# A change to a kernel

A Trainium2 kernel in Tile. Each change is traced through the code before it is run; then its result is given, and at the end why.

## The inputs

From the reference program:

~~~python
D_MODEL = 1024
BATCH = 1
SEQ = 512
DEPTH = 2
HEAD_DIM = 64
N_HEADS = D_MODEL // HEAD_DIM
SB_HEADS = N_HEADS // 2
NSA_HEADS = N_HEADS - SB_HEADS
NSA_KV_GROUPS = 2
FOX_HEADS = N_HEADS
CMP_LEN = 32
CMP_STRIDE = 16
SEL_LEN = 64
SEL_TOP = 16
WINDOW = 512
N_BRANCH = 3
Q_BLOCK = 128
ROPE_THETA = 500000.0
ROT_DIM = HEAD_DIM // 4
D_FF = 256 * ((8 * D_MODEL // 3 + 255) // 256)
CONV_WIDTH = 3
NORM_EPS = 1e-6
N_EVEN = (DEPTH + 1) // 2
N_ODD = DEPTH // 2
SB_W = SB_HEADS * HEAD_DIM
NSA_QW = NSA_HEADS * HEAD_DIM
NSA_KVW = NSA_KV_GROUPS * HEAD_DIM
EVEN_SPLITS = (SB_W, SB_W, SB_W, NSA_QW) + (NSA_KVW,) * 6 + (NSA_HEADS * N_BRANCH,)
EVEN_IN = sum(EVEN_SPLITS)
FOX_W = FOX_HEADS * HEAD_DIM
ODD_SPLITS = (FOX_W, FOX_W, FOX_W, FOX_HEADS)
ODD_IN = sum(ODD_SPLITS)
kernel_name = 'hybrid_stickbreak_nsa_fox_convffn'
_drawn_inputs = setup_inputs
def setup_inputs(seed: int = 0) -> dict:
    key = jax.random.key(seed)
    k = jax.random.split(key, 17)
    def nrm(kk, shape, scale):
        return jax.random.normal(kk, shape, jnp.float32) * scale
    d = D_MODEL
    lc = CMP_LEN * HEAD_DIM
    return {
        'x': nrm(k[0], (BATCH, SEQ, d), 1.0),
        'attn_norm': 1.0 + nrm(k[1], (DEPTH, d), 0.02),
        'ffn_norm': 1.0 + nrm(k[2], (DEPTH, d), 0.02),
        'ev_w_in': nrm(k[3], (N_EVEN, d, EVEN_IN), d ** -0.5),
        'ev_cmp_pos_k': nrm(k[4], (N_EVEN, CMP_LEN, HEAD_DIM), 0.2),
        'ev_cmp_pos_v': nrm(k[5], (N_EVEN, CMP_LEN, HEAD_DIM), 0.2),
        'ev_cmp_w_k': nrm(k[6], (N_EVEN, lc, HEAD_DIM), lc ** -0.5),
        'ev_cmp_w_v': nrm(k[7], (N_EVEN, lc, HEAD_DIM), lc ** -0.5),
        'ev_w_out': nrm(k[8], (N_EVEN, SB_W + NSA_QW, d), (SB_W + NSA_QW) ** -0.5),
        'od_w_in': nrm(k[9], (N_ODD, d, ODD_IN), d ** -0.5),
        'od_b_f': 2.0 + nrm(k[10], (N_ODD, FOX_HEADS), 0.5),
        'od_w_out': nrm(k[11], (N_ODD, FOX_W, d), FOX_W ** -0.5),
        'ffn_w_in': nrm(k[12], (DEPTH, d, 2 * D_FF), d ** -0.5),
        'ffn_conv_w': nrm(k[13], (DEPTH, CONV_WIDTH, D_FF), CONV_WIDTH ** -0.5),
        'ffn_conv_b': nrm(k[14], (DEPTH, D_FF), 0.02),
        'ffn_w_out': nrm(k[15], (DEPTH, D_FF, d), D_FF ** -0.5),
        'final_norm': 1.0 + nrm(k[16], (d,), 0.02),
    }
def setup_inputs(seed=0):
    import zlib
    import numpy as np
    out = dict(_drawn_inputs(seed))
    spreads = {}
    factors = {'attn_norm': 3.165,
     'ffn_norm': 2.782,
     'ev_cmp_pos_k': 8.0,
     'ffn_conv_b': 4.187,
     'final_norm': 2.864}
    for name, (base, spread) in spreads.items():
        noise = np.random.default_rng([zlib.crc32(name.encode()), seed]).standard_normal(out[name].shape)
        drawn = base * np.exp(spread * noise) if base else spread * noise
        out[name] = jnp.asarray(drawn.astype(out[name].dtype))
    for name, factor in factors.items():
        out[name] = (out[name] * factor).astype(out[name].dtype)
    return out
~~~

## The kernel

This version passes the check below. Parts that the changes do not touch are left out, as marked.

~~~python
import math
from contextlib import ExitStack
import numpy as np
import concourse.bass as bass
import concourse.tile as tile
from concourse import mybir
from concourse._compat import with_exitstack
F32 = mybir.dt.float32
F32R = mybir.dt.float32r
BF = mybir.dt.bfloat16
AF = mybir.ActivationFunctionType
ALU = mybir.AluOpType
AX = mybir.AxisListType
PSUM = bass.MemoryType.PSUM
P = 128
SEQ = 512
D = 1024
NK = D // P
NF = 22
NB = SEQ // P
NEG = -1.0e30
EPS = 1e-6
POFF = {0: 0, 1: 512, 3: 896, 2: 1024}
EOFF = [0, 128, 384, 768]
# ... lines 25 to 43 stand in the diff
    pe, act, dve, pool, sp = nc.tensor, nc.scalar, nc.vector, nc.gpsimd, nc.sync
    EP = ctx.enter_context
    cp = EP(tc.tile_pool(name="cp", bufs=1))
    xp = EP(tc.tile_pool(name="xp", bufs=1))
    wp = EP(tc.tile_pool(name="wp", bufs=2))
    pp = EP(tc.tile_pool(name="pp", bufs=2, space=PSUM))
    def mm(out, l, r, st, sp_):
        pe.matmul(out, l, r, start=st, stop=sp_)
    def table(last=None):
        if last is None:
            return act.preload_act_table_set("natural_log_exp_and_others").ins
        with tc.issue_after(last):
# ... lines 56 to 58 left out
    X = [xp.tile([P, SEQ], F32, name=f"x{c}") for c in range(NK)]
    XH = [xp.tile([P, SEQ], F32R, name=f"xh{c}") for c in range(NK)]
    XL = [xp.tile([P, SEQ], F32R, name=f"xl{c}") for c in range(NK)]
    ng = cp.tile([P, 5, NK], F32, name="ng")
    sp.dma_start(ng, A["ng"])
    for c in range(NK):
        sp.dma_start(X[c], A["x"][c])
    ident = cp.tile([P, P], F32, name="ident")
    identb = cp.tile([P, P], BF, name="identb")
    trib = cp.tile([P, P], BF, name="trib")
    mk = cp.tile([P, SEQ], F32, name="mk")
    ones = cp.tile([P, P], F32, name="ones")
    sp.dma_start(ident, A["ident"])
    sp.dma_start(mk, A["mk"])
    tri32 = wp.tile([P, P], F32, tag="tri32", bufs=1, name="tri32")
    sp.dma_start(tri32, A["tri"])
    sp.dma_start(ones, A["ones"])
    pool.tensor_copy(identb, ident)
    pool.tensor_copy(trib, tri32)
    conv = cp.tile([P, 2, NF, 4], F32, name="conv")
    sp.dma_start(conv, A["conv"])
    rstd = cp.tile([P, SEQ], F32, name="rstd")
    rtok = cp.tile([P, NB], F32, name="rtok")
    acc = cp.tile([P, SEQ], F32, name="acc")
    def weights(src, shape):
        w = wp.tile(shape, F32, tag="wraw", bufs=3, name="wraw")
        sp.dma_start(w, src)
        h = wp.tile(shape, F32R, tag="whi", bufs=2, name="whi")
        l = wp.tile(shape, F32R, tag="wlo", bufs=2, name="wlo")
        act.copy(h, w)
        dve.tensor_sub(l, w, h.bitcast(F32))
# ... lines 90 to 120 stand in the diff
        if c == 0:
            pool.tensor_copy(acc, sq)
        else:
            pool.tensor_add(acc, acc, sq)
        if not (final or hold):
            scale_x(c, layer)
    def scale_x(c, layer):
        g = ng[:, layer, c:c + 1]
        act.activation(XH[c], X[c], AF.Copy, scale=g)
        dve.scalar_tensor_tensor(XL[c], X[c], g, XH[c].bitcast(F32), op0=ALU.mult, op1=ALU.subtract)
    def feed_late(m, layer):
        feed(m, layer, hold=m >= NK - 2)
        if m == NK - 1:
            scale_x(NK - 2, layer)
            scale_x(NK - 1, layer)
    def inv_sqrt(r, ss, n):
        t = wp.tile([P, SEQ], F32, tag="sq", bufs=2, name="rs_t")
        u = wp.tile([P, SEQ], F32, tag="sq", bufs=2, name="rs_u")
        t, u = t[:, :n], u[:, :n]
        dve.tensor_scalar(t, ss, 1.0 / D, EPS, op0=ALU.mult, op1=ALU.add)
        act.activation(u, t, AF.Ln)
        act.activation(r, u, AF.Exp, scale=-0.5)
        dve.tensor_mul(u, r, r)
# ... lines 144 to 154 stand in the diff
    for c in range(NK):
        feed(c, 0)
    def split_q(qp, qf, name, rows=(0, 64)):
        qh = qp.tile([P, SEQ], F32R, tag="st_h", bufs=1, name="st_h")
        ql = qp.tile([P, SEQ], F32R, tag="st_l", bufs=1, name="st_l")
        act.copy(qh, qf)
        dve.tensor_sub(ql, qf, qh.bitcast(F32))
        q = qp.tile([P, 2, SEQ], F32R, tag="q2", bufs=2, name=name)
        for hd in range(2):
            for d0, s in ((rows[hd], qh), (64 - rows[hd], ql)):
                sp.dma_start(q[d0:d0 + 64, hd].bitcast(F32), s[hd * 64:hd * 64 + 64].bitcast(F32))
        return q
    def split_k(qp, kf, tag, bufs):
        kh = qp.tile([P, SEQ], F32R, tag="st_h", bufs=1, name="st_h")
        kl = qp.tile([P, SEQ], F32R, tag=tag + "l", bufs=bufs, name=tag + "l")
        act.copy(kh, kf)
        dve.tensor_sub(kl, kf, kh.bitcast(F32))
        k2 = qp.tile([P, 2, SEQ], F32R, tag=tag, bufs=bufs, name=tag)
        for hd in range(2):
            for d0 in (0, 64):
                sp.dma_start(k2[d0:d0 + 64, hd].bitcast(F32), kh[hd * 64:hd * 64 + 64].bitcast(F32))
        return k2, kl
    def evac(qp, ps, scale):
        f = qp.tile([P, SEQ], F32, tag="qf", bufs=2, name="qf")
        if scale == 1.0:
            dve.tensor_mul(f, ps, rstd)
        else:
            dve.scalar_tensor_tensor(f, ps, scale, rstd, op0=ALU.mult, op1=ALU.mult)
        return f
    def put_v(vt, h0, nh, tb, ps, c0):
        src = ps[:, c0:c0 + nh * 64].rearrange("p (h d) -> p h d", d=64)
        r = rtok[:, tb:tb + 1]
        act.activation(vt[:, h0:h0 + nh, tb, 0:64], src, AF.Copy, scale=r)
        dve.scalar_tensor_tensor(vt[:, h0:h0 + nh, tb, 64:128], src, r,
                                 vt[:, h0:h0 + nh, tb, 0:64].bitcast(F32),
                                 op0=ALU.mult, op1=ALU.subtract)
    def scores(ps, i, q, hd, k2, kl, kd, more=None):
        w = P * (i + 1)
        t = slice(i * P, i * P + P)
        r0 = 64 * kd
        mm(ps[:, 0:w], q[:, hd, t], k2[:, kd, 0:w], True, False)
# ... lines 196 to 218 stand in the diff
        act.copy(tmp[a:a + 64], o[b:b + 64])
        dve.tensor_add(of[a:a + 64], o[a:a + 64], tmp[a:a + 64])
# ... lines 221 to 286 stand in the diff
            ap = es.enter_context(tc.tile_pool(name="ap0", bufs=2))
            c0 = es.enter_context(tc.tile_pool(name="c0", bufs=1))
            rc = c0.tile([P, SEQ], F32, name="rc")
            rs = c0.tile([P, SEQ], F32, name="rs")
            sp.dma_start(rc, A["ropec"])
            sp.dma_start(rs, A["ropes"])
            OH = [c0.tile([P, SEQ], F32R, name=f"oh{c}") for c in range(NK - 2)] + XH[NK - 2:]
            OL = [c0.tile([P, SEQ], F32R, name=f"ol{c}") for c in range(NK - 2)] + XL[NK - 2:]
            gates = c0.tile([P, NB, 24], F32, name="gates")
            gate = c0.tile([P, 3, 8, NB], F32, name="gate")
            Q, K, VT = {}, {}, {}
            def rope(f):
                s = ap.tile([P, SEQ], F32, tag="lt", bufs=2, name="swp")
# ... lines 300 to 303 left out
                u = ap.tile([P, SEQ], F32, tag="lt", bufs=2, name="rp")
# ... lines 305 to 307 left out
            def q_use(key, rp):
                def use(ps):
                    f = evac(qp, ps, 0.125)
                    if rp:
                        rope(f)
                    Q[key] = (split_q(qp, f, "q2", (64 * (key[1] // 2),) * 2 if rp else (0, 64)), f)
                return use
            def k_use(key, rp, tag, bufs):
                def use(ps):
                    f = evac(qp, ps, 1.0)
                    if rp:
                        rope(f)
                    K[key] = split_k(qp, f, tag, bufs)
                return use
            def v_use(key, nh):
                vt = ap.tile([P, nh, NB, P], F32R, tag="vt", bufs=2, name="vt")
                VT[key] = vt
                def use(tb, ps):
                    put_v(vt, 0, nh, tb, ps, 0)
                    if key == "n":
                        act.activation(gates[:, tb], ps[:, 256:280], AF.Exp, scale=nrt[:, tb:tb + 1])
                return use
            U = A["wu0"]
# ... lines 331 to 354 stand in the diff
                    f = evac(qp, ps, 1.0)
                    t2 = ap.tile([P, 2, SEQ], F32, tag="e", bufs=2, name="t2")
                    for g in range(2):
                        sp.dma_start(t2[0:64, g], f[g * 64:g * 64 + 64])
                        sp.dma_start(t2[64:128, g, 0:SEQ - 1], f[g * 64:g * 64 + 64, 1:SEQ])
                    pt = c0.tile([P, 16], F32, name="pos" + key)
                    sp.dma_start(pt, A["pos" + key])
                    wc = ap.tile([P, 16, 64], F32, tag="ph", bufs=2, name="wc")
                    sp.dma_start(wc, A["wc" + key])
                    gt = ap.tile([P, 16, 2, 31], F32, tag="pl", bufs=2, name="gt")
                    for g in range(2):
                        for half in range(2):
                            v = t2[:, g, half * 16:half * 16 + 496]
# ... lines 368 to 374 stand in the diff
                            mm(ps2[0:64, 0:62], wc[:, lp], gg, lp == 0, lp == 15)
                        else:
                            mm(ps2[0:62, 0:64], gg, wc[:, lp], lp == 0, lp == 15)
                    if key == "k":
                        kc = c0.tile([64, 2, 31], F32, name="kc")
                        dve.tensor_copy(kc.rearrange("p g c -> p (g c)"), ps2[0:64, 0:62])
# ... lines 381 to 386 left out
                        sp.dma_start(tab, A["ctab"])
# ... lines 388 to 390 left out
                        bd = c0.tile([P, 2, 2, 32], F32, name="bd")
                        pool.memset(bd, 0.0)
                        for g in range(2):
                            for hh in range(2):
                                sp.dma_start(bd[hh * 64:hh * 64 + 64, g, hh, 0:31], kc[:, g])
                        T2["bd"] = bd
                    else:
                        vc = c0.tile([64, 64], F32, name="vc")
                        dve.tensor_copy(vc[0:62], ps2[0:62, 0:64])
                        vz = c0.tile([64, 2, 2, P], F32, name="vz")
                        pool.memset(vz, 0.0)
                        for g in range(2):
                            for hh in range(2):
                                sp.dma_start(vz[hh * 32:hh * 32 + 31, g, hh, 0:64], vc[g * 31:g * 31 + 31])
                        T2["vz"] = vz
                return use
            def make_gates():
                g = gates.rearrange("p t c -> p (t c)")
                dve.tensor_scalar(g, g, 1.0, None, op0=ALU.add)
                dve.reciprocal(g, g)
                dve.tensor_copy(gate.rearrange("p b h t -> p t h b"),
                                gates.rearrange("p t (h b) -> p t h b", b=3))
            cm = c0.tile([P, NB, 32], F32, name="cm")
# ... lines 414 to 512 stand in the diff
            qp = es.enter_context(tc.tile_pool(name="qp1", bufs=2))
            ap = es.enter_context(tc.tile_pool(name="ap1", bufs=2))
            c1 = es.enter_context(tc.tile_pool(name="c1", bufs=1))
            OH = [c1.tile([P, SEQ], F32R, name=f"oh{c}") for c in range(NK - 2)] + XH[NK - 2:]
            OL = [c1.tile([P, SEQ], F32R, name=f"ol{c}") for c in range(NK - 2)] + XL[NK - 2:]
            bf = c1.tile([P, 16], F32, name="bf")
            sp.dma_start(bf, A["bf"])
            sel32 = c1.tile([P, 16], F32, name="sel32")
            sp.dma_start(sel32, A["sel"])
            sel = c1.tile([P, 16, P], F32R, name="sel")
            pool.tensor_copy(sel, sel32.unsqueeze(2).to_broadcast([P, 16, P]))
            lf = c1.tile([P, NB, P], F32, name="lf")
            pool.memset(lf, 0.0)
            ch = c1.tile([P, SEQ], F32R, name="ch")
            uo = c1.tile([P, SEQ], F32, name="uo")
            sp.dma_start(uo, A["uo"])
            Q, K, VT = {}, {}, {}
            U = A["wu1"]
            def q_use(key):
                def use(ps):
                    Q[key] = split_q(qp, evac(qp, ps, 0.125), "q2")
                return use
            def k_use(key):
                def use(ps):
                    K[key] = split_k(qp, evac(qp, ps, 1.0), "k2", 2)
                return use
            def v_use(g):
                vt = ap.tile([P, 4, NB, P], F32R, tag="vt", bufs=2, name="vt")
                VT[g] = vt
                def use(tb, ps):
                    if g == 0:
                        y = c1.tile([P, 16], F32, name="fy")
                        ab = c1.tile([P, 16], F32, name="fab")
                        dve.scalar_tensor_tensor(y, ps[:, 256:272], rtok[:, tb:tb + 1], bf, op0=ALU.mult, op1=ALU.add)
                        act.activation(ab, y, AF.Abs)
                        act.activation(ab, ab, AF.Exp, scale=-1.0)
                        act.activation(ab, ab, AF.Ln, bias=1.0)
                        dve.tensor_scalar(y, y, 0.0, None, op0=ALU.min)
                        dve.tensor_sub(lf[:, tb, 0:16], y, ab)
                        dve.tensor_copy(lf[:, tb, 32:48], lf[:, tb, 0:16])
                    put_v(vt, 0, 4, tb, ps, 0)
                return use
            def wv(g):
# ... lines 556 to 596 stand in the diff
    for c in range(NK):
        dve.scalar_tensor_tensor(X[c], X[c], ng[:, 4, c:c + 1], rstd, op0=ALU.mult, op1=ALU.mult)
        sp.dma_start(A["out"][c], X[c])
def _units(w):
# ... lines 601 to 605 left out
def _consts():
    f = np.float32
    inv = (f(500000.0) ** (-(np.arange(8, dtype=f) * f(2.0) / f(16)))).astype(f)
    def rope(pos):
        ang = (pos.astype(f)[:, None] * inv[None, :]).astype(f)
        c, s = np.cos(ang).astype(f), np.sin(ang).astype(f)
        C = np.ones((64, len(pos)), f)
        S = np.zeros((64, len(pos)), f)
        C[0:8], C[8:16] = c.T, c.T
        S[0:8], S[8:16] = -s.T, s.T
        return C, S
    C, S = rope(np.arange(SEQ))
# ... lines 618 to 622 left out
    sel = np.zeros((P, 16), f)
    sel[np.arange(16), np.arange(16)] = -1.0
    sel[np.arange(16) + 32, np.arange(16)] = -1.0
    return dict(
        ident=np.eye(P, dtype=f),
        tri=np.where(q[None, :] < q[:, None], 0.0, NEG).astype(f),
        mk=np.concatenate([np.zeros((P, 384), f), np.where(q[None, :] <= q[:, None], 0.0, NEG).astype(f)], 1),
# ... lines 630 to 635 left out
def layout(inp):
# ... lines 637 to 643 left out
    sq, sk, sv, nq, kc, vc, ksl, vsl, kwn, vwn, g = [w[:, o[n]:o[n + 1]] for n in range(11)]
# ... lines 645 to 648 left out
    for n, key in (("k", "ev_cmp_pos_k"), ("v", "ev_cmp_pos_v")):
# ... lines 650 to 666 left out
def kernel(**inputs):
# ... lines 668 to 671 left out
    A = {n: nc.dram_tensor(n, a.shape, mybir.dt.from_np(a.dtype), kind="ExternalInput").ap() for n, a in arrays.items()}
    A["out"] = nc.dram_tensor("out", (NK, P, SEQ), F32, kind="ExternalOutput").ap()
# ... lines 674 to 677 left out
~~~

## The check

Each version is built for the chip and then run in the instruction-level simulator with its race detector on. The run must end, and the outputs must be finite and agree with the reference within bounds. A version can fail by a data race, a semaphore race, a deadlock, NaN or inf, wrong values, a read of memory that it has not written, or a refusal by the build. The simulator fills memory that was never written with NaN and refuses most reads of bytes that still belong to an earlier tile. Tile gives a tile its slot at its first write; tiles of one tag take their slots in the order in which the code first writes them, while other ready work may be reordered; a deadlock over slots is found when the kernel is built. The race detector takes semaphore waits and drains, with what follows from them, as order. Queue order serves between TensorE's matmuls and transposes, except in the row-tile case below; on another engine it does not order a compute instruction's write after an earlier compute instruction's read, whatever the distance. It also counts as data races, when nothing orders them, two engines on one PSUM bank and 32-partition quadrant, reads included; two matmuls from different row tiles of one tiling mode into one bank and quadrant; and two Pool instructions in which different Q7 cores both read or both write the same 16 partitions, the cores being counted from each operand's start partition. A wait on an engine's compute instruction covers its earlier compute instructions. Most reads of SBUF or PSUM bytes last written under another tensor's name are refused, padding included.

## Change 1, to the kernel above

~~~diff
--- before.py
+++ after.py
@@ -25,19 +25,50 @@
 G0 = [0, 256, 512]
 L0V = [256, 256, 280]
 L1V = [272, 256, 256, 256]
-def drive(*gens):
-    items = [[g, n, 0] for g, n in gens]
-    while items:
-        items.sort(key=lambda t: t[2] / t[1])
-        it = items[0]
-        try:
-            next(it[0])
-            it[2] += 1
-        except StopIteration:
-            items.remove(it)
-def chain(*gs):
-    for g in gs:
-        yield from g
+class Fill:
+    def __init__(self):
+        self.q = []
+    def add(self, *gens):
+        self.q.extend([g, False] for g in gens)
+    def _start(self, n):
+        for it in self.q[:n]:
+            if not it[1]:
+                it[1] = True
+                next(it[0])
+    def step(self, n):
+        while n > 0 and self.q:
+            self._start(2)
+            try:
+                next(self.q[0][0])
+                n -= 1
+            except StopIteration:
+                self.q.pop(0)
+    def all(self):
+        while self.q:
+            self.step(1)
+def pipeline(heads, fill, steps):
+    prev = None
+    for n, h in enumerate(list(heads) + [None]):
+        seq = []
+        for i in range(NB):
+            if h is not None:
+                seq.append(lambda i=i: h.S(i))
+            if prev is not None and i < 3:
+                seq.append(lambda i=i: prev.T(i))
+        if h is not None:
+            seq.append(h.N)
+        if prev is not None:
+            seq.append(lambda: prev.V(0))
+            seq.append(lambda: prev.V(1))
+            seq.append(prev.O)
+        f = steps(n)
+        done = 0
+        for m, a in enumerate(seq):
+            a()
+            want = f * (m + 1) // len(seq)
+            fill.step(want - done)
+            done = want
+        prev = h
 @with_exitstack
 def trunk(ctx, tc, A):
     nc = tc.nc
@@ -90,31 +121,31 @@
         return h, l
     def unit(src, use):
         h, l = weights(src, [P, NK, P])
-        ps = pp.tile([P, SEQ], F32, tag="mm", bufs=3, name="mm")
         yield
+        ps = pp.tile([P, SEQ], F32, tag="mm", bufs=2, name="mm")
         for k in range(NK):
             mm(ps, h[:, k], XH[k], k == 0, False)
             mm(ps, l[:, k], XH[k], False, False)
             mm(ps, h[:, k], XL[k], False, k == NK - 1)
+            if k == NK - 1:
+                use(ps)
             yield
-        use(ps)
-        yield
     def vgroup(srcs, n, use):
         ws = [weights(s, [P, NK // 2, n]) for s in srcs]
         yield
         for tb in range(NB):
             t = slice(tb * P, tb * P + P)
-            ps = pp.tile([P, SEQ], F32, tag="mm", bufs=3, name="mm")
+            ps = pp.tile([P, SEQ], F32, tag="mm", bufs=2, name="mm")
             for k in range(NK):
                 h, l = ws[k // 4]
                 o = ps[:, 0:n]
                 mm(o, XH[k][:, t], h[:, k % 4], k == 0, False)
                 mm(o, XH[k][:, t], l[:, k % 4], False, False)
                 mm(o, XL[k][:, t], h[:, k % 4], False, k == NK - 1)
-                if k % 4 == 3:
+                if k == NK - 1:
+                    use(tb, ps)
+                if k % 2 == 1:
                     yield
-            use(tb, ps)
-            yield
     def feed(c, layer, final=False, hold=False):
         sq = wp.tile([P, SEQ], F32, tag="sq", bufs=2, name="sq")
         act.activation(sq, X[c], AF.Square)
@@ -144,11 +175,11 @@
         dve.scalar_tensor_tensor(u, t, -0.5, u, op0=ALU.mult, op1=ALU.mult)
         dve.scalar_tensor_tensor(r, u, 1.5, r, op0=ALU.add, op1=ALU.mult)
     def norm_stats(tok):
-        ps = pp.tile([P, SEQ], F32, tag="mm", bufs=3, name="mm")
+        ps = pp.tile([P, SEQ], F32, tag="mm", bufs=2, name="mm")
         mm(ps, ones, acc, True, True)
         inv_sqrt(rstd, ps, SEQ)
         if tok:
-            ps2 = pp.tile([P, SEQ], F32, tag="mm", bufs=3, name="mm")
+            ps2 = pp.tile([P, SEQ], F32, tag="mm", bufs=2, name="mm")
             for tb in range(NB):
                 mm(ps2[:, tb:tb + 1], acc[:, tb * P:tb * P + P], ones[:, 0:1], True, True)
             inv_sqrt(rtok, ps2[:, :NB], NB)
@@ -196,23 +227,83 @@
         mm(ps[:, 0:w], q[r0:r0 + 64, hd, t], kl[r0:r0 + 64, 0:w], False, more is None)
         if more is not None:
             more(ps, w, i)
-    def pv(ap, e, vt, vh, o, first, last):
-        ph = ap.tile([P, 1280], F32R, tag="ph", bufs=2, name="ph")
-        pl = ap.tile([P, 1280], F32R, tag="pl", bufs=2, name="pl")
-        for grp, (g0, g1) in (((0,), (0, 512)), ((1, 3), (512, 1024)), ((2,), (1024, 1280))):
+    class Head:
+        def __init__(self, ap, q, hd, k, kd, vt, vh, get_o, first, last, more=None, gate=None, done=None):
+            self.__dict__.update(locals())
+            self.started = False
+        def start(self):
+            if self.started:
+                return
+            self.started = True
+            for n in ("q", "k", "vt", "gate"):
+                v = getattr(self, n)
+                if callable(v):
+                    setattr(self, n, v())
+            self.e = self.ap.tile([P, 1280], F32, tag="e", bufs=2, name="e")
+            self.nm = self.ap.tile([P, NB], F32, tag="nm", bufs=2, name="nm")
+            self.dn = self.ap.tile([P, NB], F32, tag="dn", bufs=2, name="dn")
+        def S(self, i):
+            self.start()
+            w = P * (i + 1)
+            ps = pp.tile([P, SEQ], F32, tag="s", bufs=3, name="s")
+            scores(ps, i, self.q, self.hd, *self.k, self.kd, self.more)
+            ei = self.e[:, EOFF[i]:EOFF[i] + w]
+            nm, dn = self.nm[:, i:i + 1], self.dn[:, i:i + 1]
+            dve.tensor_tensor_reduce(ei, ps[:, 0:w], mk[:, 384 - P * i:512], scale=-1.0, scalar=3.0e38,
+                                     op0=ALU.add, op1=ALU.min, accum_out=nm)
+            act.activation(ei, ei, AF.Exp, bias=nm, scale=-1.0, accum_out=dn)
+        def N(self):
+            dve.reciprocal(self.dn, self.dn)
+            if self.gate is not None:
+                dve.tensor_mul(self.dn, self.dn, self.gate)
+            for i in range(NB):
+                ei = self.e[:, EOFF[i]:EOFF[i] + P * (i + 1)]
+                pool.tensor_scalar(ei, ei, self.dn[:, i:i + 1], 1.0, op0=ALU.mult, op1=ALU.mult)
+        def T(self, n):
+            if n == 0:
+                self.ph = self.ap.tile([P, 1280], F32R, tag="ph", bufs=2, name="ph")
+                self.pl = self.ap.tile([P, 1280], F32R, tag="pl", bufs=2, name="pl")
+            grp, (g0, g1) = (((0,), (0, 512)), ((1, 3), (512, 1024)), ((2,), (1024, 1280)))[n]
             ps = pp.tile([P, SEQ], F32, tag="t", bufs=2, name="t")
             for j in grp:
                 for i in range(j, NB):
                     o0 = POFF[j] - g0 + (i - j) * P
-                    pe.transpose(ps[:, o0:o0 + P], e[:, EOFF[i] + j * P:EOFF[i] + j * P + P], ident)
-            act.copy(ph[:, g0:g1], ps[:, 0:g1 - g0])
-            dve.tensor_sub(pl[:, g0:g1], ps[:, 0:g1 - g0], ph[:, g0:g1].bitcast(F32))
-            yield
-        for n, j in enumerate((0, 1, 3, 2)):
-            w = SEQ - j * P
-            mm(o[:, j * P:SEQ], vt[:, vh, j], ph[:, POFF[j]:POFF[j] + w], first and n == 0, False)
-            mm(o[:, j * P:SEQ], vt[:, vh, j], pl[:, POFF[j]:POFF[j] + w], False, last and n == 3)
-            yield
+                    pe.transpose(ps[:, o0:o0 + P], self.e[:, EOFF[i] + j * P:EOFF[i] + j * P + P], ident)
+            ph, pl = self.ph[:, g0:g1], self.pl[:, g0:g1]
+            act.copy(ph, ps[:, 0:g1 - g0])
+            dve.tensor_sub(pl, ps[:, 0:g1 - g0], ph.bitcast(F32))
+        def V(self, n):
+            if n == 0:
+                self.o = self.get_o()
+            for j in ((0, 1), (3, 2))[n]:
+                w = SEQ - j * P
+                o, v = self.o[:, j * P:SEQ], self.vt[:, self.vh, j]
+                mm(o, v, self.ph[:, POFF[j]:POFF[j] + w], self.first and j == 0, False)
+                mm(o, v, self.pl[:, POFF[j]:POFF[j] + w], False, self.last and j == 2)
+        def O(self):
+            if self.done is not None:
+                self.done(self.o)
+    class SbHead(Head):
+        def S(self, i):
+            self.start()
+            w = P * (i + 1)
+            ps = pp.tile([P, SEQ], F32, tag="s", bufs=3, name="s")
+            def more(ps, w, i):
+                mm(ps[:, i * P:w], identb, trib, False, True)
+            scores(ps, i, self.q, self.hd, *self.k, self.kd, more)
+            z = ps[:, 0:w]
+            ei = self.e[:, EOFF[i]:EOFF[i] + w]
+            lt = self.ap.tile([P, SEQ], F32, tag="lt", bufs=2, name="lt")
+            l = lt[:, 0:w]
+            act.activation(l, z, AF.Abs)
+            act.activation(l, l, AF.Exp, scale=-1.0)
+            act.activation(l, l, AF.Ln, bias=1.0)
+            dve.scalar_tensor_tensor(l, z, 0.0, l, op0=ALU.max, op1=ALU.add)
+            dve.tensor_tensor_scan(ei[:, ::-1], l[:, ::-1], l[:, ::-1], 0.0, op0=ALU.add, op1=ALU.bypass)
+            dve.tensor_sub(ei, z, ei)
+            act.activation(ei, ei, AF.Exp)
+        def N(self):
+            pass
     def out_head(ap, o, hd, of):
         a, b = (0, 64) if hd == 0 else (64, 0)
         tmp = wp.tile([P, SEQ], F32, tag="sq", bufs=2, name="otmp")
@@ -221,66 +312,23 @@
     def out_pair(of, oh, ol, c):
         act.copy(oh[c], of)
         dve.tensor_sub(ol[c], of, oh[c].bitcast(F32))
-    def softmax_head(ap, q, hd, k2, kl, vt, vh, o, first, last, kd, more=None, gate=None):
-        e = ap.tile([P, 1280], F32, tag="e", bufs=2, name="e")
-        nm = ap.tile([P, NB], F32, tag="nm", bufs=2, name="nm")
-        dn = ap.tile([P, NB], F32, tag="dn", bufs=2, name="dn")
-        for i in range(NB):
-            w = P * (i + 1)
-            ps = pp.tile([P, SEQ], F32, tag="s", bufs=2, name="s")
-            scores(ps, i, q, hd, k2, kl, kd, more)
-            ei = e[:, EOFF[i]:EOFF[i] + w]
-            dve.tensor_tensor_reduce(ei, ps[:, 0:w], mk[:, 384 - P * i:512], scale=-1.0, scalar=3.0e38,
-                                     op0=ALU.add, op1=ALU.min, accum_out=nm[:, i:i + 1])
-            act.activation(ei, ei, AF.Exp, bias=nm[:, i:i + 1], scale=-1.0, accum_out=dn[:, i:i + 1])
-            yield
-        dve.reciprocal(dn, dn)
-        if gate is not None:
-            dve.tensor_mul(dn, dn, gate)
-        for i in range(NB):
-            ei = e[:, EOFF[i]:EOFF[i] + P * (i + 1)]
-            pool.tensor_scalar(ei, ei, dn[:, i:i + 1], 1.0, op0=ALU.mult, op1=ALU.mult)
+    def proj(m, srcs, oh, ol, use=None):
+        n = len(oh)
+        ws = [(weights(src, [P, kn, P]), kn) for src, kn in srcs]
         yield
-        yield from pv(ap, e, vt, vh, o, first, last)
-    def sb_head(ap, q, hd, k2, kl, vt, vh, o):
-        e = ap.tile([P, 1280], F32, tag="e", bufs=2, name="e")
-        for i in range(NB):
-            w = P * (i + 1)
-            ps = pp.tile([P, SEQ], F32, tag="s", bufs=2, name="s")
-            def more(ps, w, i):
-                mm(ps[:, i * P:w], identb, trib, False, True)
-            scores(ps, i, q, hd, k2, kl, hd, more=more)
-            z = ps[:, 0:w]
-            ei = e[:, EOFF[i]:EOFF[i] + w]
-            lt = ap.tile([P, SEQ], F32, tag="lt", bufs=2, name="lt")
-            l = lt[:, 0:w]
-            act.activation(l, z, AF.Abs)
-            act.activation(l, l, AF.Exp, scale=-1.0)
-            act.activation(l, l, AF.Ln, bias=1.0)
-            dve.scalar_tensor_tensor(l, z, 0.0, l, op0=ALU.max, op1=ALU.add)
-            dve.tensor_tensor_scan(ei[:, ::-1], l[:, ::-1], l[:, ::-1], 0.0, op0=ALU.add, op1=ALU.bypass)
-            dve.tensor_sub(ei, z, ei)
-            act.activation(ei, ei, AF.Exp)
-            yield
-        yield
-        yield from pv(ap, e, vt, vh, o, True, True)
-    def proj_out(srcs, oh, ol, nl, use=None):
-        n = len(oh)
-        for m in range(NK):
-            ps = pp.tile([P, SEQ], F32, tag="mm", bufs=3, name="mm")
-            k = 0
-            for (src, kn) in srcs(m):
-                h, l = weights(src, [P, kn, P])
-                for kk in range(kn):
-                    mm(ps, h[:, kk], oh[k], k == 0, False)
-                    mm(ps, l[:, kk], oh[k], False, False)
-                    mm(ps, h[:, kk], ol[k], False, k == n - 1)
-                    k += 1
-                    yield
-            dve.tensor_add(X[m], X[m], ps)
-            if use is not None:
-                use(m)
-            yield
+        ps = pp.tile([P, SEQ], F32, tag="mm", bufs=2, name="mm")
+        k = 0
+        for (h, l), kn in ws:
+            for kk in range(kn):
+                mm(ps, h[:, kk], oh[k], k == 0, False)
+                mm(ps, l[:, kk], oh[k], False, False)
+                mm(ps, h[:, kk], ol[k], False, k == n - 1)
+                k += 1
+                if k == n:
+                    dve.tensor_add(X[m], X[m], ps)
+                    if use is not None:
+                        use(m)
+                yield
     def layer0():
         with ExitStack() as es:
             qp = es.enter_context(tc.tile_pool(name="qp0", bufs=2))
@@ -331,24 +379,26 @@
             def wv(g):
                 a = A[f"wv0_{g}"]
                 return [a[0], a[1]]
-            def sb_pair(p):
-                of = ap.tile([P, SEQ], F32, tag="of", bufs=1, name="of")
-                for hd in range(2):
-                    h = 2 * p + hd
-                    o = pp.tile([P, SEQ], F32, tag="o", bufs=1, name="o")
-                    yield from sb_head(ap, Q[p][0], hd, *K[p], VT[h // 4], h % 4, o)
-                    out_head(ap, o, hd, of)
-                    yield
-                out_pair(of, OH, OL, p)
+            OF = {}
+            def new_o():
+                o = pp.tile([P, SEQ], F32, tag="o", bufs=1, name="o")
+                return o
+            def head_done(c, hd):
+                def done(o):
+                    if hd == 0:
+                        OF[c] = ap.tile([P, SEQ], F32, tag="of", bufs=1, name="of")
+                    out_head(ap, o, hd, OF[c])
+                    if hd == 1:
+                        out_pair(OF[c], OH, OL, c)
+                return done
             nrt = c0.tile([P, NB], F32, name="nrt")
-            gq = unit(U[0], q_use(0, False))
-            next(gq)
+            fl = Fill()
+            fl.add(unit(U[0], q_use(0, False)))
+            fl._start(1)
             norm_stats(True)
             dve.tensor_scalar(nrt, rtok, -1.0, None, op0=ALU.mult)
-            for _ in gq:
-                pass
-            drive((unit(U[4], k_use(0, False, "k2", 2)), 10))
-            drive((vgroup(wv(0), 256, v_use(0, 4)), 13))
+            fl.add(unit(U[4], k_use(0, False, "k2", 2)), vgroup(wv(0), 256, v_use(0, 4)))
+            fl.all()
             T2 = {}
             def c_use(key):
                 def use(ps):
@@ -368,7 +418,7 @@
                             v = v.rearrange("p (c r two) -> p r c two", r=8, two=2)[:, :, :, 0]
                             b = pt[:, half * 8:half * 8 + 8].unsqueeze(2).to_broadcast([P, 8, 31])
                             dve.tensor_add(gt[:, half * 8:half * 8 + 8, g], v, b)
-                    ps2 = pp.tile([P, SEQ], F32, tag="s", bufs=2, name="s")
+                    ps2 = pp.tile([P, SEQ], F32, tag="s", bufs=3, name="s")
                     for lp in range(16):
                         gg = gt[:, lp].rearrange("p g c -> p (g c)")
                         if key == "k":
@@ -414,99 +464,123 @@
             cv = c0.tile([P, NB], F32, name="cv")
             sp.dma_start(cm, A["cmask"])
             sp.dma_start(cv, A["cvalid"])
-            def cmp_pair(p):
+            class CmpHead:
+                def __init__(self, p):
+                    self.p = p
+                def S(self, i):
+                    if i:
+                        return
+                    p = self.p
+                    qf = Q["n", p][1]
+                    ps = pp.tile([P, SEQ], F32, tag="s", bufs=3, name="s")
+                    bd = T2["bd"][:, p // 2].rearrange("p h c -> p (h c)")
+                    for i in range(NB):
+                        mm(ps[:, i * 64:i * 64 + 64], qf[:, i * P:i * P + P], bd, True, True)
+                    s = ap.tile([P, NB, 2, 32], F32, tag="cs", bufs=1, name="cs")
+                    m = ap.tile([P, NB, 2], F32, tag="cmx", bufs=1, name="cmx")
+                    z = ps[:, 0:256].rearrange("p (t h c) -> p t h c", h=2, c=32)
+                    dve.tensor_tensor(s, z, cm.unsqueeze(2).to_broadcast([P, NB, 2, 32]), op=ALU.add)
+                    dve.tensor_reduce(m, s, axis=AX.X, op=ALU.max)
+                    dve.tensor_tensor(s, s, m.unsqueeze(3).to_broadcast([P, NB, 2, 32]), op=ALU.subtract)
+                    act.activation(s, s, AF.Exp)
+                    dve.tensor_reduce(m, s, axis=AX.X, op=ALU.add)
+                    dve.reciprocal(m, m)
+                    dve.tensor_mul(m, m, cv.unsqueeze(2).to_broadcast([P, NB, 2]))
+                    dve.tensor_mul(m, m, gate[:, 0, 2 * p:2 * p + 2].rearrange("p h t -> p t h"))
+                    dve.tensor_tensor(s, s, m.unsqueeze(3).to_broadcast([P, NB, 2, 32]), op=ALU.mult)
+                    self.s = s
+                def T(self, n):
+                    if n < 2:
+                        return
+                    pt = pp.tile([P, SEQ], F32, tag="t", bufs=2, name="t")
+                    for i in range(NB):
+                        pe.transpose(pt[0:64, i * P:i * P + P], self.s[:, i].rearrange("p h c -> p (h c)"), ident)
+                    pc = ap.tile([64, SEQ], F32, tag="pc", bufs=1, name="pc")
+                    act.copy(pc, pt[0:64])
+                    T2["pc"] = pc
+                def N(self):
+                    pass
+                def V(self, n):
+                    pass
+                def O(self):
+                    pass
+            def nsa_heads(p):
+                yield CmpHead(p)
                 g = p // 2
-                qf = Q["n", p][1]
-                ps = pp.tile([P, SEQ], F32, tag="s", bufs=2, name="s")
-                bd = T2["bd"][:, g].rearrange("p h c -> p (h c)")
-                for i in range(NB):
-                    mm(ps[:, i * 64:i * 64 + 64], qf[:, i * P:i * P + P], bd, True, True)
-                s = ap.tile([P, NB, 2, 32], F32, tag="cs", bufs=1, name="cs")
-                m = ap.tile([P, NB, 2], F32, tag="cmx", bufs=1, name="cmx")
-                z = ps[:, 0:256].rearrange("p (t h c) -> p t h c", h=2, c=32)
-                dve.tensor_tensor(s, z, cm.unsqueeze(2).to_broadcast([P, NB, 2, 32]), op=ALU.add)
-                dve.tensor_reduce(m, s, axis=AX.X, op=ALU.max)
-                dve.tensor_tensor(s, s, m.unsqueeze(3).to_broadcast([P, NB, 2, 32]), op=ALU.subtract)
-                act.activation(s, s, AF.Exp)
-                dve.tensor_reduce(m, s, axis=AX.X, op=ALU.add)
-                dve.reciprocal(m, m)
-                dve.tensor_mul(m, m, cv.unsqueeze(2).to_broadcast([P, NB, 2]))
-                dve.tensor_mul(m, m, gate[:, 0, 2 * p:2 * p + 2].rearrange("p h t -> p t h"))
-                dve.tensor_tensor(s, s, m.unsqueeze(3).to_broadcast([P, NB, 2, 32]), op=ALU.mult)
-                yield
-                pt = pp.tile([P, SEQ], F32, tag="t", bufs=2, name="t")
-                for i in range(NB):
-                    pe.transpose(pt[0:64, i * P:i * P + P], s[:, i].rearrange("p h c -> p (h c)"), ident)
-                pc = ap.tile([64, SEQ], F32, tag="lt", bufs=2, name="pc")
-                act.copy(pc, pt[0:64])
-                T2["pc"] = pc
-                yield
-            def nsa_pair(p):
-                yield from cmp_pair(p)
-                pc = T2["pc"]
-                g = p // 2
-                of = ap.tile([P, SEQ], F32, tag="of", bufs=1, name="of")
                 for hd in range(2):
+                    box = []
+                    def first_o(hd=hd, box=box):
+                        o = new_o()
+                        mm(o, T2["vz"][:, g, hd], T2["pc"], True, False)
+                        box.append(o)
+                        return o
                     h = 2 * p + hd
-                    o = pp.tile([P, SEQ], F32, tag="o", bufs=1, name="o")
-                    mm(o, T2["vz"][:, g, hd], pc, True, False)
                     for b, key in ((1, "s"), (2, "w")):
-                        yield from nsa_branch(p, g, hd, h, b, key, o)
-                    out_head(ap, o, hd, of)
-                    yield
-                out_pair(of, OH, OL, 4 + p)
-            def nsa_branch(p, g, hd, h, b, key, o):
-                k2, kl2 = K[key]
-                yield from softmax_head(ap, Q["n", p][0], hd, k2, kl2, VT["n"], 2 * (b - 1) + g, o, False, b == 2,
-                                        g, gate=gate[:, b, h])
-            drive((sb_pair(0), 26), (chain(unit(U[1], q_use(1, False)), unit(U[5], k_use(1, False, "k2", 2))), 20))
-            drive((sb_pair(1), 26), (chain(unit(U[2], q_use(2, False)), unit(U[6], k_use(2, False, "k2", 2)),
-                                           vgroup(wv(1), 256, v_use(1, 4))), 33))
-            drive((sb_pair(2), 26), (chain(unit(U[3], q_use(3, False)), unit(U[7], k_use(3, False, "k2", 2)),
-                                           unit(U[12], c_use("k")), unit(U[13], c_use("v"))), 40))
-            drive((sb_pair(3), 26), (chain(vgroup(wv(2), 280, v_use("n", 4)), unit(U[14], k_use("s", True, "k2", 2)),
-                                           unit(U[15], k_use("w", True, "k2", 2)), unit(U[8], q_use(("n", 0), True))), 43))
+                        yield Head(ap, lambda: Q["n", p][0], hd, lambda key=key: K[key], g, lambda: VT["n"],
+                                   2 * (b - 1) + g, first_o if b == 1 else (lambda box=box: box[0]), False, b == 2,
+                                   gate=gate[:, b, h], done=head_done(4 + p, hd) if b == 2 else None)
+            fl.add(unit(U[1], q_use(1, False)), unit(U[5], k_use(1, False, "k2", 2)),
+                   unit(U[2], q_use(2, False)), unit(U[6], k_use(2, False, "k2", 2)),
+                   vgroup(wv(1), 256, v_use(1, 4)),
+                   unit(U[3], q_use(3, False)), unit(U[7], k_use(3, False, "k2", 2)),
+                   unit(U[12], c_use("k")), unit(U[13], c_use("v")),
+                   vgroup(wv(2), 280, v_use("n", 4)),
+                   unit(U[14], k_use("s", True, "k2", 2)), unit(U[15], k_use("w", True, "k2", 2)),
+                   unit(U[8], q_use(("n", 0), True)))
+            heads = [SbHead(ap, lambda p=p: Q[p][0], hd, lambda p=p: K[p], hd,
+                            lambda p=p: VT[p // 2], (2 * p + hd) % 4, new_o, True, True, done=head_done(p, hd))
+                     for p in range(4) for hd in range(2)]
+            pipeline(heads, fl, lambda n: 15)
+            fl.all()
             make_gates()
-            for p in range(4):
-                nxt = [(unit(U[9 + p], q_use(("n", p + 1), True)), 10)] if p < 3 else []
-                drive((nsa_pair(p), 52), *nxt)
-            drive((proj_out(lambda m: [(A["wo0"][m], NK)], OH, OL, 1, lambda m: feed_late(m, 1)), 80))
+            part = lambda m: proj(m, [(A["wo0"][m][:, 0:4], 4)], OH[:4], OL[:4])
+            nq = lambda p: unit(U[8 + p], q_use(("n", p), True))
+            fl.add(nq(1), part(0), part(1), nq(2), part(2), part(3), nq(3), part(4), part(5), part(6), part(7))
+            heads = [h for p in range(4) for h in nsa_heads(p)]
+            pipeline(heads, fl, lambda n: 3)
+            fl.all()
+            fl.add(*[proj(m, [(A["wo0"][m][:, 4:8], 4)], OH[4:], OL[4:], lambda m: feed_late(m, 1)) for m in range(NK)])
+            fl.all()
     layer0()
     def ffn(layer, nl, final):
         norm_stats(False)
         with ExitStack() as es:
             fp = es.enter_context(tc.tile_pool(name=f"fp{layer}", bufs=2))
+            fl = Fill()
             for half in range(2):
                 GH, GL = [], []
-                for c in range(11 * half, 11 * half + 11):
+                def pair(c):
                     cw = conv[:, layer, c]
-                    a = fp.tile([P, SEQ], F32, tag="a", bufs=2, name="a")
-                    t = fp.tile([P, SEQ], F32, tag="tt", bufs=2, name="tt")
-                    b = fp.tile([P, SEQ], F32, tag="b", bufs=2, name="b")
+                    box = []
                     def use_a(ps):
+                        a = fp.tile([P, SEQ], F32, tag="a", bufs=2, name="a")
+                        t = fp.tile([P, SEQ], F32, tag="tt", bufs=2, name="tt")
+                        box.append(t)
                         dve.tensor_mul(a, ps, rstd)
                         act.activation(t, a, AF.Identity, bias=cw[:, 3:4], scale=cw[:, 2:3])
                         dve.scalar_tensor_tensor(t[:, 2:], a[:, :SEQ - 2], cw[:, 0:1], t[:, 2:], op0=ALU.mult, op1=ALU.add)
                         dve.scalar_tensor_tensor(t[:, 1:], a[:, :SEQ - 1], cw[:, 1:2], t[:, 1:], op0=ALU.mult, op1=ALU.add)
                         silu.append(act.activation(t, t, AF.Silu).ins)
                     def use_b(ps):
+                        b = fp.tile([P, SEQ], F32, tag="b", bufs=2, name="b")
                         dve.tensor_mul(b, ps, rstd)
-                        dve.tensor_mul(b, b, t)
+                        dve.tensor_mul(b, b, box[0])
                         gh = fp.tile([P, SEQ], F32R, tag="gh", bufs=14, name="gh")
                         gl = fp.tile([P, SEQ], F32R, tag="gl", bufs=14, name="gl")
                         act.copy(gh, b)
                         dve.tensor_sub(gl, b, gh.bitcast(F32))
                         GH.append(gh)
                         GL.append(gl)
-                    for _ in unit(A["wfi"][layer, 2 * c], use_a):
-                        pass
-                    for _ in unit(A["wfi"][layer, 2 * c + 1], use_b):
-                        pass
+                    return unit(A["wfi"][layer, 2 * c], use_a), unit(A["wfi"][layer, 2 * c + 1], use_b)
+                for c in range(11 * half, 11 * half + 11):
+                    fl.add(*pair(c))
+                fl.all()
                 if half:
                     table(silu[-1])
                 src = lambda m: [(A["wfo6"][layer, m, half], 6), (A["wfo5"][layer, m, half], 5)]
                 use = (lambda m: feed(m, nl, final)) if half else None
-                drive((proj_out(src, GH, GL, nl, use), 1))
+                fl.add(*[proj(m, src(m), GH, GL, use) for m in range(NK)])
+                fl.all()
     ffn(0, 2, False)
     def layer1():
         with ExitStack() as es:
@@ -556,41 +630,50 @@
                 a = A[f"wv1_{g}"]
                 return [a[0], a[1]]
             def cums():
-                ps = pp.tile([P, SEQ], F32, tag="s", bufs=2, name="s")
+                ps = pp.tile([P, SEQ], F32, tag="s", bufs=3, name="s")
                 for tb in range(NB):
                     mm(ps[:, tb * P:SEQ], lf[:, tb], uo[:, 0:SEQ - tb * P], tb == 0, tb == NB - 1)
                 act.copy(ch, ps)
                 dve.tensor_sub(ch[32:48], ps[32:48], ch[32:48].bitcast(F32))
-            gq = unit(U[0], q_use(0))
-            next(gq)
+            fl = Fill()
+            fl.add(unit(U[0], q_use(0)))
+            fl._start(1)
             norm_stats(True)
-            for _ in gq:
-                pass
-            drive((unit(U[8], k_use(0)), 10))
-            drive((vgroup(wv(0), 272, v_use(0)), 13))
+            fl.add(unit(U[8], k_use(0)), vgroup(wv(0), 272, v_use(0)))
+            fl.all()
             cums()
-            def fox_pair(p):
-                of = ap.tile([P, SEQ], F32, tag="of", bufs=1, name="of")
-                for hd in range(2):
-                    h = 2 * p + hd
-                    o = pp.tile([P, SEQ], F32, tag="o", bufs=1, name="o")
-                    def more(ps, w, i):
-                        mm(ps[:, 0:w], sel[:, h], ch[:, 0:w], False, True)
-                    yield from softmax_head(ap, Q[p], hd, *K[p], VT[h // 4], h % 4, o, True, True, hd, more=more)
-                    out_head(ap, o, hd, of)
-                    yield
-                out_pair(of, OH, OL, p)
-            for p in range(8):
-                nxt = []
-                if p < 7:
-                    gs = [unit(U[p + 1], q_use(p + 1)), unit(U[9 + p], k_use(p + 1))]
-                    n = 20
-                    if p % 2 == 1:
-                        gs.append(vgroup(wv(p // 2 + 1), 256, v_use(p // 2 + 1)))
-                        n += 13
-                    nxt = [(chain(*gs), n)]
-                drive((fox_pair(p), 28), *nxt)
-            drive((proj_out(lambda m: [(A["wo1"][m], NK)], OH, OL, 3, lambda m: feed_late(m, 3)), 80))
+            OF = {}
+            def new_o():
+                o = pp.tile([P, SEQ], F32, tag="o", bufs=1, name="o")
+                return o
+            def head_done(c, hd):
+                def done(o):
+                    if hd == 0:
+                        OF[c] = ap.tile([P, SEQ], F32, tag="of", bufs=1, name="of")
+                    out_head(ap, o, hd, OF[c])
+                    if hd == 1:
+                        out_pair(OF[c], OH, OL, c)
+                return done
+            def cum_pass(h):
+                def more(ps, w, i):
+                    mm(ps[:, 0:w], sel[:, h], ch[:, 0:w], False, True)
+                return more
+            part = lambda m: proj(m, [(A["wo1"][m][:, 0:4], 4)], OH[:4], OL[:4])
+            for p in range(1, 8):
+                fl.add(unit(U[p], q_use(p)), unit(U[8 + p], k_use(p)))
+                if p % 2 == 1 and p < 7:
+                    g = p // 2 + 1
+                    fl.add(vgroup(wv(g), 256, v_use(g)))
+                if p == 6:
+                    fl.add(part(0), part(1))
+            fl.add(*[part(m) for m in range(2, NK)])
+            heads = [Head(ap, lambda p=p: Q[p], hd, lambda p=p: K[p], hd, lambda p=p: VT[p // 2], (2 * p + hd) % 4,
+                          new_o, True, True, more=cum_pass(2 * p + hd), done=head_done(p, hd))
+                     for p in range(8) for hd in range(2)]
+            pipeline(heads, fl, lambda n: 12)
+            fl.all()
+            fl.add(*[proj(m, [(A["wo1"][m][:, 4:8], 4)], OH[4:], OL[4:], lambda m: feed_late(m, 3)) for m in range(NK)])
+            fl.all()
     layer1()
     ffn(1, 4, True)
     norm_stats(False)
~~~

### Trace

1. The diff in order.
   - `drive`/`chain` become `Fill` (a queue that prestarts two generators) and `pipeline` (S of one head, T/V/O of the previous).
   - `unit` takes its "mm" PSUM tile after the first yield and calls `use` before its last one. `vgroup` yields every second k. "mm" goes from 3 to 2 buffers.
   - `norm_stats` follows suit. `softmax_head`, `sb_head` and `pv` become `Head` and `SbHead`; "s" goes from 2 to 3 buffers.
   - `proj_out` becomes `proj` per m.
   - Layer 0 gets `new_o`, `head_done`, `CmpHead`, a new "pc" tag, `nsa_heads`, and an output projection split 0:4 and 4:8.
   - `ffn` allocates a, t and b inside the callbacks. Layer 1 is queued like layer 0.

2. PSUM banks: mm 2 + s 3 + t 2 + o 1 = 8. The Trainium skill's PSUM page gives eight 2 KiB banks per partition, and each tile is one bank. It fits.

3. Generator mechanics. The first `next` stops after `weights`, so `_start` never meets StopIteration. A unit then costs 8 steps, a vgroup 4*4 = 16, a half projection 4. `use` runs inside the last counted step, so a Q or K exists once its count is reached.

4. Are operands published before a layer 0 head starts? Cumulative fill: Q1 8, K1 16, Q2 24, K2 32, VT1 48, Q3 56, K3 64, U12 72, U13 80, VT n 96, Ks 104, Kw 112, Qn0 120. Pair p starts at round 2p with 30p steps done. p=1 has 30 against 16, p=2 has 60 against 48, p=3 has 90 against 64. All keys exist, and `start` fixes the objects.

5. Layer 1, 12 per round, so 24p steps before pair p. Needs: p=1 16; p=2 48 of 48; p=3 64 of 72; p=4 96 of 96, with VT2 at 80; p=5 112 of 120; p=6 144 of 144, with VT3 at 128; p=7, after parts 0 and 1, 168 of 168. Each tight case lands exactly at the preceding round's end, since the last `want` equals f. NSA: Qn1 8 before 15, Qn2 24 before 30, Qn3 40 before 45.

6. Can weight prestart block? With U at the head (one "whi") and a vgroup next (two), the third `act.copy(h, w)` waits for U's slot. U's matmuls follow in code but need only U's weights, XH, XL and an "mm" bank, none behind that copy. The two-piece FFN projection holds h0,h1 and waits with h2,h3 on the current one's matmuls. No cycle.

7. K["w"] reuses K3's slot. It is written at step 112, 7 into round 7; 15*6//11 = 8, so it comes after action 6 (T2) and before S(3) of head 7, which still reads K3. Does S(3) wait for K["w"]? It needs an "s" bank and "lt". The two rope tiles in "lt" precede it, but rope needs only f and finishes before `split_k` asks for the k2 slots. "st_h" is not used by S(3). S(3) runs, K3 is released, K["w"] follows.

8. `t2` in tag "e" is sharper. U13 ends at step 80, 5 into round 5, after T(1) of head 4. e4 and e5 hold both slots, and ps2 stands in tag "s" before S(2) of head 5. t2 needs e4 released, which needs T(2) of head 4, later in code. T(2) reads e4, complete since round 4, uses a "t" bank and the already placed ph4/pl4. It needs nothing from head 5's S(2). Then t2, gt, ps2 and S(2) proceed. wc can take the other slot of its tag, since ph4 holds only one. For U12 the use falls after V(0) of head 3, with T(2) of head 3 already issued.

9. vt reuse: layer 0 "n" starts after step 80 in round 5, when VT0's last V was in round 4. Layer 1 VT2 starts in round 5 against round 4, VT3 in round 9 against round 8. q2 and qf reuse also follows the last S or Cmp reads.

10. XH[6] and XH[7] serve as OH[6] and OH[7], XL[6] and XL[7] as OL[6] and OL[7]. In layer 0, `nq(3)` ends at step 40 in round 13, and pair 2's O is in round 15. In layer 1 the last unit ends at 168, the end of round 13, and OH[6] is written in round 14. The first-half projections read only OH[:4]: pair 3 of layer 1 finishes in round 8 and part(0) starts in round 12. In the last projection `scale_x` on 6 and 7 comes after m=7's final matmul. X += in halves does not alter XH, and `feed` comes only after the second half.

11. NSA accumulation: `first_o` issues `mm(o, ..., True, False)`, both branches pass first False, and only b=2 ends the group at j=2. No other group enters the "o" bank; that answers the skill's warning that another first matmul in the bank would clear written bits. pc is written in round 5p+1 and read in 5p+2 and 5p+4; its next write is in 5p+6. cs and cmx are likewise renewed five rounds later. `box` is fresh for each hd, and lambdas bind key, box and p correctly.

12. Head contents: all four S fill e, N scales on Pool from SBUF, T reads a round later. Reciprocal, gate, scan and exp keep their operands. In `ffn`, t goes through `box`, `use_a(c)` precedes `use_b(c)`, and `fl.all()` drains before GH is rebound. The table preload still follows the last Silu. No new operand meets a different engine or memory.

13. Space in layer 0, bytes per partition: cp 8,576; xp 49,152; wp 13,440+8,960+8,960+512+4,096 = 35,968; qp0 2,048+8,192+8,192+4,096+4,096 = 26,624; ap0 4,096+10,240+128+16,384+10,240+10,240+2,048+1,024+32+2,048 = 56,480; c0 visible 33,216. Sum 210,016 against about 208 KiB, so about 2,976 remain. `tab` and its neighbours are in left-out lines; a table for 62 columns is a few hundred bytes. Layer 1 has no new tag.

14. Weighing: the riskiest new access is `t2` on tag "e" amid head 5, closed by T(2) of head 4 needing neither t2 nor ps2. Next is the 2,048 bytes of "pc", which the visible sum holds. Value order, operand timing and slot order all close. The forecast is a run that ends with matching outputs.

Verdict before the run: it passes the check (chance of passing: 83 in 100).

### Result

The version passed the check.

## Why change 1 passed

A near version read memory that it had not written, or went out of bounds:

~~~text
RuntimeError: Attempt to read data for sbuf tensor tt_3564 (id: 464) accessed memory that's potentially conflicting with
  - st_l_2825 (line 190, id: 374)
~~~

From that version to this one:

~~~diff
--- before.py
+++ after.py
@@ -550,10 +550,11 @@
             for half in range(2):
                 GH, GL = [], []
-                for c in range(11 * half, 11 * half + 11):
+                def pair(c):
                     cw = conv[:, layer, c]
-                    a = fp.tile([P, SEQ], F32, tag="a", bufs=2, name="a")
-                    t = fp.tile([P, SEQ], F32, tag="tt", bufs=2, name="tt")
-                    b = fp.tile([P, SEQ], F32, tag="b", bufs=2, name="b")
+                    box = []
                     def use_a(ps):
+                        a = fp.tile([P, SEQ], F32, tag="a", bufs=2, name="a")
+                        t = fp.tile([P, SEQ], F32, tag="tt", bufs=2, name="tt")
+                        box.append(t)
                         dve.tensor_mul(a, ps, rstd)
                         act.activation(t, a, AF.Identity, bias=cw[:, 3:4], scale=cw[:, 2:3])
@@ -562,6 +563,7 @@
                         silu.append(act.activation(t, t, AF.Silu).ins)
                     def use_b(ps):
+                        b = fp.tile([P, SEQ], F32, tag="b", bufs=2, name="b")
                         dve.tensor_mul(b, ps, rstd)
-                        dve.tensor_mul(b, b, t)
+                        dve.tensor_mul(b, b, box[0])
                         gh = fp.tile([P, SEQ], F32R, tag="gh", bufs=14, name="gh")
                         gl = fp.tile([P, SEQ], F32R, tag="gl", bufs=14, name="gl")
@@ -570,6 +572,7 @@
                         GH.append(gh)
                         GL.append(gl)
-                    fl.add(unit(A["wfi"][layer, 2 * c], use_a), unit(A["wfi"][layer, 2 * c + 1], use_b))
-                    fl.step(8 if c == 11 * half else 16)
+                    return unit(A["wfi"][layer, 2 * c], use_a), unit(A["wfi"][layer, 2 * c + 1], use_b)
+                for c in range(11 * half, 11 * half + 11):
+                    fl.add(*pair(c))
                 fl.all()
                 if half:
~~~

The place most easily broken is the FFN gate. `use_b` of channel block c must read the `t` that `use_a` of the same c wrote, although the work now runs later from a queue.

In the near version `a`, `t` and `b` were loop variables of `ffn`, which Python closures look up when called. There `fl.step(8 if c == 11 * half else 16)` finished only the first block's `use_a`. The next trip rebound `t`; its 16 steps then ran the first block's `use_b`, and only afterwards the next block's `use_a`. So `dve.tensor_mul(b, b, t)` read a "tt" tile with no write before it. The message reports a read of `tt_3564` over bytes of `st_l_2825`, a tile of an earlier pool. It names no reading instruction, but every other read of `t` stands in `use_a` after the write there, so it is this multiply.

Here `pair(c)` gives each block its own scope, so `cw` and `box` are fixed. `use_a` allocates `t`, appends it to `box` and writes it, and `use_b` reads `box[0]`. With 8 steps per unit, `use_a` runs first. This is needed all the more because every pair is added before `fl.all()`. The deciding rule is Python's late binding, seen in the code. The refusal of bytes owned by another tile comes from the message.

On a chip. No chip run of this version is shown, and a pass in the simulator leaves that open.

The trace in hindsight. The trace came nearest in step 12: "`t` goes through `box`, `use_a(c)` precedes `use_b(c)`". Step 11 checked that the NSA lambdas bind `key`, `box` and `p`, but the trace did not ask what shared loop variables in `ffn` would do under deferred calls, and step 14 ranked `t2` and "pc" as riskiest.

Step 13 is false: "2,048+8,192+8,192+4,096+4,096 = 26,624" leaves out one of "st_h" and "st_l", each 2,048. The pool qp0 is 28,672, the visible sum 212,064, and about 750 bytes remain of about 212,800, not "2,976 remain". Its "a few hundred bytes" for `tab` rested on left-out lines. The pass settles that the build finds space, and that the tight slot orders of steps 6 to 8 do not deadlock.

To carry over. When inline callbacks are moved into a queue that runs them later, check for each captured loop variable which trip's tile it names when the callback runs, and that this tile's write comes before the read.
